# A change to a kernel

A Trainium2 kernel in raw Bass. Each change is traced through the code before it is run; then its result is given, and at the end why.

## The inputs

From the reference program:

~~~python
D_MODEL = 1024
BATCH = 1
SEQ = 256
DEPTH = 2
D_MIX = D_MODEL
HG_HEADS = 4
HG_DK = 64
HG_DV = 64
HG_QK = HG_HEADS * HG_DK
HG_W = HG_HEADS * HG_DV
GD_HEADS = 4
GD_DK = 128
GD_DV = 128
GD_QK = GD_HEADS * GD_DK
GD_W = GD_HEADS * GD_DV
RG_W = D_MIX - HG_W - GD_W
RG_BLOCKS = 4
RG_BD = RG_W // RG_BLOCKS
RG_C = 8.0
CONV_W = 4
D_FF = 2816
CHUNK = 64
EPS = 1e-6
SPLIT_SIZES = (HG_QK, HG_QK, HG_W, HG_W, GD_QK, GD_QK, GD_W, GD_W, GD_HEADS, GD_HEADS, RG_W, RG_W)
SPLIT_POINTS = tuple(int(p) for p in np.cumsum(SPLIT_SIZES)[:-1])
N_IN = int(sum(SPLIT_SIZES))
DEPTH_2 = 1
PLE_DIM = 256
RET_HEADS = 4
RET_QK_DIM = 256
RET_V_DIM = 512
RET_CHUNK = 128
RET_ROPE_BASE = 10000.0
DIL_GROUPS = ((128, 1), (512, 4), (2048, 16))
DIL_SLOTS = 8
DIL_HEAD_DIM = 64
DIL_BLOCK = 128
ROPE_THETA = 500000.0
ROPE_DIM = DIL_HEAD_DIM // 4
D_FF_2 = 4 * D_MODEL
RET_QK_W = RET_HEADS * RET_QK_DIM
RET_V_W = RET_HEADS * RET_V_DIM
DIL_HEADS = len(DIL_GROUPS) * DIL_SLOTS
def setup_inputs(seed=0):
    out = dict(first_inputs(seed))
    for name, value in second_inputs(seed + 1).items():
        if name != "x":
            out[name + "_2"] = value
    return out
def setup_inputs(seed=0):
    import zlib
    import numpy as np
    out = dict(_drawn_inputs(seed))
    spreads = {}
    factors = {'hg_norm_w': 4.696,
     'gd_norm_w': 3.373,
     'rg_br': 6.645,
     'rg_bi': 4.56,
     'norm_ffn2': 3.65,
     'b_gate_2': 8.0,
     'g_post_mix_2': 4.082,
     'g_pre_mlp_2': 12.963,
     'g_post_mlp_2': 19.656,
     'g_pre_ple_2': 33.549,
     'b_ple_gate_2': 64.0,
     'g_post_ple_2': 25.806}
    for name, (base, spread) in spreads.items():
        noise = np.random.default_rng([zlib.crc32(name.encode()), seed]).standard_normal(out[name].shape)
        drawn = base * np.exp(spread * noise) if base else spread * noise
        out[name] = jnp.asarray(drawn.astype(out[name].dtype))
    for name, factor in factors.items():
        out[name] = (out[name] * factor).astype(out[name].dtype)
    return out
~~~

## The kernel

This version passes the check below. Parts that the changes do not touch are left out, as marked.

~~~python
from contextlib import ExitStack
import numpy as np
import concourse.bass as bass
from concourse import mybir
ALU = mybir.AluOpType
ACT = mybir.ActivationFunctionType
AX = mybir.AxisListType
F32 = mybir.dt.float32
F32R = mybir.dt.float32r
I32 = mybir.dt.int32
P = 128
T = 256
NT = T // P
D = 1024
KD = D // P
DEPTH = 2
D_FF = 2816
PC = 256
PANEL = KD * PC
# ... lines 20 to 50 left out
def shape_constants():
# ... lines 52 to 77 left out
    for j in range(2):
        for window, dil in ((128, 1), (512, 4), (2048, 16)):
            dist = q + j * P - np.arange((j + 1) * P)[None, :]
            ok = (dist >= 0) & (dist % dil == 0) & (dist // dil <= window // dil)
            parts.append(np.where(ok, 0, -1e30))
    return c, decay.reshape(P, -1).astype(f), np.concatenate(parts, 1).astype(f)
def build(nc, ap, out, stop_at=None):
    ctx = ExitStack()
    with ctx:
        def sb(name, shape, dt=F32):
            return ctx.enter_context(nc.sbuf_tensor(name, shape, dt))
        sems = {}
        def sem(name):
            if name not in sems:
                sems[name] = ctx.enter_context(nc.semaphore(name))
            return sems[name]
# ... lines 94 to 101 stand in the diff
        u32 = sb("u32", [P, KD, T])
        sq = sb("sq", [P, KD, T])
        act_t = sb("act_t", [P, 2, 2 * T])
        hid = sb("hid", [P, 2, 2 * T])
        rstd = sb("rstd", [P, T])
        cols = sb("cols", [P, NCOL])
        cst = sb("cst", [P, NCONST])
        rg_w = sb("rg_w_sb", [P, DEPTH * 4 * P])
        gates_c = sb("gates_c", [8, T])
        small = sb("small", [P, 160])
        bias = sb("bias", [P, 2])
        one_row = sb("one_row", [P, P])
        arena = sb("arena", [P, 17450])
        acc = ctx.enter_context(nc.psum_tensor("acc", [P, KD * T], F32))
        colb = ctx.enter_context(nc.psum_tensor("colb", [P, 3, 2 * T], F32))
# ... lines 117 to 119 left out
        def tail(l):
            return [colb[:, (tail_c[l] + i) % 3, :] for i in (2, 0, 1)] + [aux[:, :]]
# ... lines 122 to 141 left out
        z = hid[:, :, :].rearrange("p a (b t) -> p (a b) t", t=T)
# ... lines 143 to 164 left out
        gt = [act_t[0:8, 0, 0:T], act_t[0:8, 0, T:2 * T], act_t[0:8, 1, 0:T], act_t[0:8, 1, T:2 * T]] + \
            [arena[0:8, A1 + T * i:A1 + T * i + T] for i in range(5)]
        de = sq[:, :, :].rearrange("p (s a) t -> p s (a t)", s=4)
        hg_scores = [colb[:, 0, :], colb[:, 1, :], colb[:, 2, :], aux[:, :]]
        hrs = act_t[:, 0, :]
# ... lines 170 to 188 left out
        dtok = arena[:, 9216:9216 + 8 * PC].rearrange("p (s j n) -> p s j n", s=2, j=NT)
# ... lines 190 to 192 left out
        ya = view(13568, KD, T)
        dmask = view(15616, 1, N_DIL)[:, 0, :]
        dcs = view(16768, 2, NT * DIL_HALF)
        dang = view(16800, 4, NT * DIL_HALF)
        drop = view(16864, 4, NT * 4 * DIL_HALF)[:, :, 0:NT * 4 * DIL_HALF]
        sga = view(0, KD, T)
        yb = view(2048, KD, T)
        gate_t = view(2048, KD, T)
        p32 = view(6144, 2, T)
        posc = small[:, 40:42]
        dmax = small[:, 48:64]
        drow = small[:, 64:80]
        drinv = small[:, 80:96]
# ... lines 206 to 234 stand in the diff
            schedule.append(("panel", r))
            return r
        def wide(w, c0, ready, dst):
            nonlocal n_col, n_act
            for half in range(2):
                get = (lambda kk, half=half: u_op(4 * half + kk))
                r = dict(p=len(panels), src=w[:, 4 * half:4 * half + 4, c0:c0 + 2 * PC], kt=KD // 2, nc=2 * PC, kind="W",
                         xop=get, ready=ready, half=half, c=n_col, by="act", dst=dst)
                panels.append(r)
                schedule.append(("panel", r))
            for m in range(NT):
                n_act += 1
                bank_users.append(("act", n_act))
                n_col += 1
            r["n"] = n_act
            return r
        def step(name, **more):
            schedule.append((name, dict(panel=len(panels), nx=count["x"], op=len(ops), **more)))
        def g_op(n_ops):
            def get(kk):
                return tuple(gained_chunk(t, n_ops, kk // 2)[:, kk % 2, :] for t in (op_hi, op_lo))
            return get
        def u_op(kk):
            return u_hi[:, kk, :], u_lo[:, kk, :]
        def fill(**more):
            count["fill"] += 1
            early[0] = EARLY
            early[1] = dict(n=count["fill"], panel=len(panels), ops=len(ops), **more)
# ... lines 263 to 272 left out
        def x_update(kind, **more):
            count["x"] += 1
            step("x_update", kind=kind, group=count["group"], **more)
            if kind in ("half", "whole"):
                acc_reader[0] = ("x_updated", 4 * count["x"])
            if kind == "post":
                count["normed"] += 1
                acc_reader[0] = ("acc_normed", count["normed"])
        def operand(src, ready):
            r = dict(r=len(ops), src=src, ready=ready)
            ops.append(r)
            return r
        def op_tiles(r):
            def get(kk):
                s = r["r"] % OP_SLOTS
                return op_hi[:, s, T * kk:T * kk + T], op_lo[:, s, T * kk:T * kk + T]
            return get
        def kpn(w):
            return w.rearrange("(k p) n -> p k n", p=P)
        def row_gemm_panel(w, i, r, first, last, base=None):
            if r is not None:
                ready = [("op_ready", r["r"] + 1)]
                r["panel"] = len(panels)
                get = op_tiles(r)
            else:
                ready = base[0]
                get = (lambda kk, i=i: base[1](2 * i + kk))
            if first and acc_reader[0]:
                ready = ready + [acc_reader[0]]
            panel(kpn(w)[:, 2 * i:2 * i + 2, :], 2, D, "row", get, ready, first=first, last=last)
            if last:
                count["group"] += 1
        def ffn(layer, gain, gate, up, down):
            f = pre_norm(gain, KD * layer)
# ... lines 307 to 313 stand in the diff
                if (layer, i, gain) == (0, 2, "norm_ffn1"):
# ... lines 315 to 321 stand in the diff
                    row_gemm_panel(down, i - 1, todo, i == 1, False)
                step("op_hi", r=r)
                todo = r
            step("op_lo", r=todo)
            row_gemm_panel(down, n - 1, todo, n == 1, True)
            x_update("half")
        def mixer(l):
            f = pre_norm("norm_mix", KD * l)
            w = kpn(ap["w_in"][l])
            ready = [("u_ready", 4 * f)]
            def cp(c0, n, kind, evac, by="act"):
                return panel(w[:, :, c0:c0 + n], KD, n, kind, u_op, ready, by=by, evac=evac)["n"]
            def y_operand(i, ready):
                r = operand(u32[:, 2 * i:2 * i + 2, :].rearrange("p a b -> p (a b)"), [ready])
# ... lines 336 to 338 left out
            def gd_panel(i):
                return cp(1024 + i * PC, PC, "A", ("copy", gd_in[:, 2 * i:2 * i + 2, 3:], 0))
            b = cp(RGX0, PC, "A", ("copy", rg_in[:, :, 3:], 0))
            e = gd_panel(0)
            for i in range(1, 6):
                n = gd_panel(i)
                if i == 1:
                    cp(GATES0, P, "A", ("copy", gt[0], 0, 8), by="dve")
# ... lines 347 to 355 left out
            d = cp(RGX0 + PC, PC, "A", ("gelu", rgate))
            step("gd_conv", l=l, i=5, evac=e)
            step("gd_ss", l=l)
            cp(256, PC, "A", ("sigmoid", hf))
            step("rg_gates", l=l)
            e = cp(0, PC, "A", ("silu", hq))
            step("spread", l=l)
            step("rg_scan", l=l, evac=d)
            cp(2560, PC, "A", ("silu", z[:, 0:2, :]))
            step("gd_scores", l=l)
            cp(768, PC, "A", ("silu", hgate))
# ... lines 367 to 371 left out
            e = cp(512, PC, "B", ("copy", hv, 0))
# ... lines 373 to 391 left out
            tail_c[l] = n_col
            ready = [("gd_orstd", 2 * l + 1)]
            e = cp(2560 + PC, PC, "A", ("silu", z[:, 2:4, :]))
# ... lines 395 to 409 left out
        def second_block():
# ... lines 411 to 415 left out
            w = kpn(ap["w_in_2"][0])
            ready = [("u_ready", 4 * f)]
            def cp(c0, kind, evac):
                return panel(w[:, :, c0:c0 + PC], KD, PC, kind, u_op, ready, by="act", evac=evac)["n"]
            step("ret_tables")
            for i in range(8):
                e = cp(i * PC, "A", ("copy", rqk[:, 2 * i:2 * i + 2, :], 0))
# ... lines 423 to 426 left out
            for i in range(4):
                e = wide(w, 2048 + 2 * i * PC, ready, rv[:, :, 2 * i * PC:2 * (i + 1) * PC])["n"]
            for i in range(8):
                e = cp(4096 + i * PC, "A", ("silu", rg[:, 2 * i:2 * i + 2, :]))
# ... lines 431 to 436 left out
            for h in range(RET_H):
# ... lines 438 to 445 left out
                for i in range(2):
# ... lines 447 to 449 left out
                    rs[h].append(r)
# ... lines 451 to 455 left out
            for i in range(6):
                r = wide(w, base + 2 * i * PC, ready, dtok[:, i % 2, :, :])
# ... lines 458 to 462 left out
            for i in range(3):
                e = wide(w, base + 3072 + 2 * i * PC, ready, av[:, :, 2 * i * PC:2 * (i + 1) * PC])["n"]
# ... lines 465 to 468 left out
            for i in range(4):
                r = panel(w[:, :, 10752 + i * PC:10752 + (i + 1) * PC], KD, PC, "A", u_op, [], by="act",
                          evac=("gate_bias", act_t[:, i % 2, :], "b_gate_2", 2 * i, i))
# ... lines 472 to 475 left out
            for i in range(2):
# ... lines 477 to 479 left out
                rs.append(r)
# ... lines 481 to 484 left out
            rs_dil = len(ops)
            rs = []
            for i in range(4):
                e = cp(11776 + i * PC, "A", ("gate_bias", sga[:, 2 * i:2 * i + 2, :], "b_gate_2", KD + 2 * i, None))
                step("mixed", i=i, evac=e, dil_op=rs_dil)
                r = operand(u32[:, 2 * i:2 * i + 2, :].rearrange("p a b -> p (a b)"), [("mixed_ready", i + 1)])
                step("op_hi", r=r)
                step("op_lo", r=r)
                rs.append(r)
            for i in range(4):
                row_gemm_panel(ap["w_o_2"][0], i, rs[i], i == 0, i == 3)
            n = norm_sum("acc")
            x_update("post", norm=n, gain="g_post_mix_2")
            if stop_at == "mix2":
                return
            step("load_p")
# ... lines 501 to 507 stand in the diff
                    step("op_hi", r=todo)
                    step("op_lo", r=todo)
                if i:
                    row_gemm_panel(ap["w_down_2"][0], i - 1, todo, i == 1, False)
                r = operand(hid[:, len(ops) % 2, :], [("hid_ready", i + 1)] + [("panel_used", len(panels) + 1)] * (i == 0))
                todo = r
                if i:
                    step("op_hi", r=r)
                    step("op_lo", r=r)
            row_gemm_panel(ap["w_down_2"][0], 15, todo, False, True)
# ... lines 518 to 526 left out
            for i in range(4):
                e = panel(kpn(ap["w_ple_gate_2"][0])[:, :, i * PC:(i + 1) * PC], KD, PC, "A", u_op,
                          [("u_ready", 4 * f)], by="act",
# ... lines 530 to 535 left out
        for i, (what, r) in enumerate(schedule):
            if what == "x_update":
# ... lines 538 to 541 left out
        def col_bank_free(eng, n):
            by, done = bank_users[n]
            eng.wait_ge(sem(f"{by}_evac"), done)
        def bank_done(eng, r, b):
            if b < 3:
                eng.wait_ge(sem("acc_bank"), 3 * (r["group"] - 1) + b + 1)
            else:
                eng.wait_ge(sem("panel_used"), r["panel"])
        def log1p(eng, link, o, e, s, q):
            link(eng.tensor_tensor(s, s, e, ALU.mult))
            link(eng.tensor_tensor(q, s, s, ALU.mult))
            link(eng.tensor_scalar(o, q, 2.0 / 17, 2.0 / 15, ALU.mult, ALU.add))
            for d in (13, 11, 9, 7, 5, 3, 1):
                link(eng.tensor_tensor(o, o, q, ALU.mult))
                link(eng.tensor_scalar(o, o, 2.0 / d, None, ALU.add))
            link(eng.tensor_tensor(o, o, s, ALU.mult))
        def angles(eng, link, ang, turns, o, part, shift_turns, shift):
            magic = 12582912.0
            tt, ts = eng.tensor_tensor, eng.tensor_scalar
            link(ts(turns, ang, 1.0 / (2 * np.pi), shift_turns, ALU.mult, ALU.add))
            link(ts(turns, turns, magic, None, ALU.add))
# ... lines 563 to 566 left out
            link(tt(o, o, ang, ALU.add))
            for c_ in (c2, c3):
                link(ts(part, turns, -c_, None, ALU.mult))
                link(tt(o, o, part, ALU.add))
            link(ts(o, o, shift, 3.1415925, ALU.add, ALU.min))
# ... lines 572 to 574 left out
        def _(sp):
# ... lines 576 to 579 left out
            for what, r in schedule:
                if what == "panel":
# ... lines 582 to 594 left out
        def _(pool):
# ... lines 596 to 605 left out
            def rg_scan(r):
# ... lines 607 to 612 left out
                link(ts(ra, rt, -1.0, 1.0, ALU.mult, ALU.add))
# ... lines 614 to 628 left out
            def rope(r):
                pool.wait_ge(sem("ret_sincos"), 1)
                pool.wait_ge(sem("act_evac"), r["evac"])
                s4, c4 = bc(csin, 1, 4), bc(ccos, 1, 4)
                a, b = sq[:, 0:4, :], sq[:, 4:8, :]
                for i in range(2):
# ... lines 635 to 641 left out
                    tt(x2, x2, a, ALU.add).then_inc(sem("roped"), 1)
# ... lines 643 to 657 left out
                   "load_p": load_p}
            for what, r in schedule:
                if what in run:
                    run[what](r)
        @block.tensor
        def _(pe):
            def mm(o, a, b, start=True, stop=True):
                return pe.matmul(o, a, b, start=start, stop=stop, skip_group_check=True)
            def gemm(r):
                p = r["p"]
                for name, v in r["ready"]:
# ... lines 669 to 675 stand in the diff
                wh = split_view(w_hi, r).rearrange("p (k n) -> p k n", k=r["kt"])
                wl = split_view(w_lo, r).rearrange("p (k n) -> p k n", k=r["kt"])
                if r["kind"] == "row":
                    order = [(kk, m) for kk in range(r["kt"]) for m in range(KD)]
                    if r["last"]:
                        order = [(kk, m) for b in range(4) for kk in range(r["kt"]) for m in (2 * b, 2 * b + 1)]
                    for kk, m in order:
                        xh, xl = r["xop"](kk)
                        o = acc[:, T * m:T * m + T]
                        m_ = slice(P * m, P * m + P)
                        mm(o, wh[:, kk, m_], xh, r["first"] and kk == 0 and m % 2 == 0, False)
                        mm(o, wh[:, kk, m_], xl, False, False)
                        last = mm(o, wl[:, kk, m_], xh, False, r["last"] and kk == r["kt"] - 1)
                        if r["last"] and kk == r["kt"] - 1 and m % 2 and m < KD - 1:
                            last.then_inc(sem("acc_bank"), 1)
                elif r["kind"] == "W":
                    for m in range(NT):
                        if r["half"] == 0:
                            col_bank_free(pe, r["c"] + m - 3)
                        o = colb[:, (r["c"] + m) % 3, :]
                        m_ = slice(P * m, P * m + P)
                        for kk in range(r["kt"]):
                            xh, xl = r["xop"](kk)
                            mm(o, xh[:, m_], wh[:, kk, :], r["half"] == 0 and kk == 0, False)
                            mm(o, xh[:, m_], wl[:, kk, :], False, False)
# ... lines 701 to 706 stand in the diff
                        for kk in range(r["kt"]):
                            xh, xl = r["xop"](kk)
                            if m == 0 and kk % 2 == 0 and r.get("gained"):
                                pe.wait_ge(sem("gained"), 4 * (r["gained"] - 1) + kk // 2 + 1)
                            if m == 0 and kk % 2 == 0 and u_ready:
                                pe.wait_ge(sem("u_ready"), u_ready - 3 + kk // 2)
                            m_ = slice(P * m, P * m + P)
                            if r["kind"] == "A":
                                trio = ((wh[:, kk, m_], xh), (wh[:, kk, m_], xl), (wl[:, kk, m_], xh))
                            else:
                                trio = ((xh[:, m_], wh[:, kk, :]), (xl[:, m_], wh[:, kk, :]), (xh[:, m_], wl[:, kk, :]))
                            for i, (a, b) in enumerate(trio):
                                last = mm(o, a, b, kk == 0 and i == 0, kk == r["kt"] - 1 and i == 2)
                last.then_inc(sem("panel_used"), 1)
            def norm_sum(r):
                if r["n"] == 1:
                    pe.wait_ge(sem("ones_set"), 1)
                for kk in range(KD):
                    if kk % 2 == 0:
                        pe.wait_ge(sem("sq_ready"), 4 * (r["n"] - 1) + kk // 2 + 1)
                    last = mm(aux[:, 0:T], ones, sq[:, kk, :], kk == 0, kk == KD - 1)
                last.then_inc(sem("norm_summed"), 1)
            def gd_ss(r):
                l = r["l"]
                pe.wait_ge(sem("gd_sq"), 4 * l + 4)
                for i in range(8):
                    last = mm(acc[:, T * i:T * i + T], ones, sq[:, i, :])
                last.then_inc(sem("gd_ss"), 1)
            def rg_gates(r):
# ... lines 736 to 740 left out
                for g in range(2):
                    for t in range(2):
                        w = rg_w[:, (l * 4 + g * 2 + t) * P:(l * 4 + g * 2 + t + 1) * P]
                        last = mm(bank[g][:, T * t:T * t + T], w, xc[:, t, :])
                last.then_inc(sem("rg_gates"), 1)
            def spread(r):
# ... lines 747 to 749 left out
                for i in range(8):
                    mm(acc[:, T * i:T * i + T], k("sel", P * i, P, 8), gates_c[:, :])
# ... lines 752 to 754 left out
            def gd_scores(r):
# ... lines 756 to 758 left out
                for j in range(NT):
                    for h in range(GD_H):
                        kj = qkv[:, 4 + h, P * j:P * j + P]
                        mm(bank[j][:, P * h:P * h + P], kj, kj)
                        last = mm(bank[2 + j][:, P * h:P * h + P], kj, qkv[:, h, P * j:P * j + P])
# ... lines 764 to 771 left out
            def gd_y(r):
                l, i = r["l"], r["i"]
                for j in range(NT):
                    pe.wait_ge(sem("gd_x"), 14 * l + 2 * i + j + 1)
                    for h in range(GD_H):
                        s = slice(P * h, P * h + P)
                        last = mm(bank[j][:, s], ntm[:, j, s], xi[:, j, s])
                    last.then_inc(sem("gd_y"), 1)
            def gd_z(r):
                l, i = r["l"], r["i"]
                for j in range(NT):
                    pe.wait_ge(sem("gd_y_copied"), 12 * l + 2 * (i - 1) + j + 1)
                    for h in range(GD_H):
                        s = slice(P * h, P * h + P)
                        if i < 6:
                            mm(bank[j][:, s], xt[:, j, s], yl[:, j, s])
                        last = mm(bank[2 + j][:, s], yl[:, j, s], xt[:, j, s])
                    last.then_inc(sem("gd_z"), 1)
            def hg_level(r):
                l, n = r["l"], r["n"]
                if n == 0:
                    pe.wait_ge(sem("act_evac"), r["evac"])
# ... lines 794 to 797 left out
                for par in range(2):
                    rows = slice(64 * par, 64 * par + 64)
                    b = hg_scores[2 * (n % 2) + par]
                    for ch in range(2):
                        if n == 0:
                            e = de[rows, 0, T * ch:T * ch + T]
                            last = mm(b[:, P * ch:P * ch + P], e[:, 0:P], e[:, P:T])
                            continue
                        for j in range(NT):
# ... lines 807 to 810 left out
                            last = mm(b[:, (2 * ch + j) * P:(2 * ch + j + 1) * P], a, q)
                last.then_inc(sem("hg_scores"), 1)
            def hg_out(r):
                l = r["l"]
                pe.wait_ge(sem("hg_copied"), 9 * l + 9)
                for par in range(2):
                    for ch in range(2):
                        h = 2 * ch + par
                        o = tail(l)[0][64 * par:64 * par + 64, T * ch:T * ch + T]
                        mm(o[:, 0:P], hv[:, 0, 64 * h:64 * h + 64], hat[:, par, 2 * ch, :])
                        mm(o[:, P:T], hv[:, 0, 64 * h:64 * h + 64], hax[:, par, P * ch:P * ch + P], True, False)
                        last = mm(o[:, P:T], hv[:, 1, 64 * h:64 * h + 64], hat[:, par, 2 * ch + 1, :], False, True)
# ... lines 823 to 832 left out
            def gd_chunks(r):
                l = r["l"]
                hs = [slice(P * h, P * h + P) for h in range(GD_H)]
                def new_values(j, b):
                    pe.wait_ge(sem("gd_r"), 2 * l + j + 1)
                    for h in range(GD_H):
                        last = mm(tail(l)[b][:, hs[h]], xt[:, j, hs[h]], rr[:, h, :])
# ... lines 840 to 842 left out
                mm(tail(l)[1], head_ones, sq[:, 0:2, :].rearrange("p a b -> p (a b)")).then_inc(sem("hg_sum"), 1)
                pe.wait_ge(sem("gd_vs"), l + 1)
                for h in range(GD_H):
                    last = mm(tail(l)[0][:, hs[h]], ktok[:, h, :], vs[:, h, :])
                last.then_inc(sem("gd_state"), 1)
                pe.wait_ge(sem("gd_state_copied"), l + 1)
                for h in range(GD_H):
                    last = mm(tail(l)[1][:, hs[h]], qkv[:, 4 + h, P:T], st[:, h, :])
# ... lines 851 to 853 left out
                for h in range(GD_H):
                    o = tail(l)[(2, 0)[h // 2]][:, T * (h % 2):T * (h % 2) + T]
                    mm(o[:, 0:P], vn[:, 0, hs[h]], sc[:, 0, hs[h]])
                    mm(o[:, P:T], vn[:, 1, hs[h]], sc[:, 1, hs[h]], True, False)
                    last = mm(o[:, P:T], st[:, h, :], eq[:, h, :], False, True)
                    if h % 2:
                        last.then_inc(sem("gd_o"), 1)
            def gd_norm(r):
                for i in range(2):
                    pe.wait_ge(sem("gd_osq"), 2 * r["l"] + i + 1)
                    for h in range(2 * i, 2 * i + 2):
                        last = mm(tail(r["l"])[(1, 3)[i]][:, T * (h % 2):T * (h % 2) + T], ones, sq[:, 4 + h, :])
                    last.then_inc(sem("gd_osum"), 1)
            def ret_scores(r):
                h = r["h"]
                if h == 0:
                    pe.wait_ge(sem("roped"), 2)
                    pe.wait_ge(sem("act_evac"), r["evac"])
                for s0, n, at in ((0, T, 0), (P, P, T)):
                    for i in range(2):
                        last = mm(aux[:, at:at + n], rqk[:, 8 + 2 * h + i, s0:s0 + P], rqk[:, 2 * h + i, s0:T], i == 0, i == 1)
                last.then_inc(sem("ret_scores"), 1)
            def ret_values(r):
# ... lines 877 to 881 left out
                for i in range(4):
                    o = colb[:, i // 2, T * (i % 2):T * (i % 2) + T]
                    e = slice(RET_V * h + P * i, RET_V * h + P * i + P)
                    mm(o, rv[:, 0, e], pr[:, 0:T], True, False)
                    last = mm(o[:, P:T], rv[:, 1, e], pr[:, T:T + P], False, True)
                last.then_inc(sem("ret_y"), 1)
            def ret_norm(r):
# ... lines 889 to 892 left out
                for i in range(4):
                    last = mm(colb[:, 2, 0:T], ones, sq[:, i, :], i == 0, i == 3)
                last.then_inc(sem("ret_sum"), 1)
            def dil_turn(r):
# ... lines 897 to 900 left out
                for j in range(NT):
                    d = dtok[:, i // 2 % 2, j, PC * (i % 2):PC * (i % 2) + PC]
# ... lines 903 to 905 left out
            def dil(r):
                pe.wait_ge(sem("dil_turn_copied"), 12)
                pe.wait_ge(sem("act_evac"), r["evac"])
                pe.wait_ge(sem("ya_ready"), 1)
                def scores(a):
                    rows = slice(64 * (a % 2), 64 * (a % 2) + 64)
                    if a:
                        pe.wait_ge(sem("dil_masked"), a)
                    for j in range(NT):
                        for g in range(DIL_G):
# ... lines 916 to 918 left out
                            last = mm(o, qt[rows, t, P * j:P * j + P], kt_[rows, t, 0:n])
                    last.then_inc(sem("dil_scores"), 1)
                def turn(a):
# ... lines 922 to 924 left out
                    for g in range(DIL_G):
                        for b, at in enumerate((P * g, 3 * P + T * g, 3 * P + T * g + P)):
                            i = 3 * g + b
                            last = pe.transpose(colb[:, i // 4, P * (i % 4):P * (i % 4) + P], ds_[a % 2][:, at:at + P], ident)
                    last.then_inc(sem("dil_p_turned"), 1)
                def values(a):
                    pe.wait_ge(sem("dil_pt"), a + 1)
                    for j in range(NT):
                        o = (bank[3] if j == 0 else aux)[:, 64 * a:64 * a + 64]
                        for g in range(DIL_G):
                            v = slice(64 * (8 * g + a), 64 * (8 * g + a) + 64)
                            for s in range(j + 1):
                                last = mm(o, dp[:, P * (3 * g + j + s):P * (3 * g + j + s + 1)], av[:, s, v],
# ... lines 938 to 952 left out
            run = {"panel": gemm, "norm_sum": norm_sum, "gd_ss": gd_ss, "rg_gates": rg_gates,
# ... lines 954 to 957 left out
            for what, r in schedule:
                if what in run:
                    run[what](r)
        @block.scalar
        def _(act):
# ... lines 963 to 967 left out
            def split_hi(r):
                p = r["p"]
                act.wait_ge(sem(f"raw_loaded{p % RAW_SLOTS}"), 16 * (p // RAW_SLOTS + 1))
                if p >= SPLIT_SLOTS:
                    act.wait_ge(sem("panel_used"), p - SPLIT_SLOTS + 1)
# ... lines 973 to 979 left out
            def act_t_free(n):
                if n >= 2:
                    name, v = ops[n - 2]["ready"][0]
                    act.wait_ge(sem(name), v)
            n_wide = [0]
            def wide_out(r):
# ... lines 986 to 990 left out
                for m in range(NT):
                    if m == 0:
                        act.wait_ge(sem("wide_first"), n_wide[0])
                    else:
                        act.wait_ge(sem("panel_used"), r["p"] + 1)
                    act.activation(r["dst"][:, m, :], colb[:, (r["c"] + m) % 3, :], ACT.Copy).then_inc(sem("act_evac"), 1)
            def panel(r):
                split_hi_to(r["p"] + 1)
                if r.get("scaled"):
                    fill(r["fill"], r["half"])
                    split_hi_to(r["p"] + 2)
                if r["kind"] == "W":
                    wide_out(r)
# ... lines 1004 to 1009 stand in the diff
                    act.wait_ge(sem("panel_used"), r["p"] + 1)
                src = colb[:, r["c"] % 3, :]
                src2 = src.rearrange("p (a b) -> p a b", b=T)
                what = r["evac"]
                if what[0] == "silu_h":
                    act_t_free(what[1])
                    ins = act.activation(act_t[:, what[1] % 2, :], src, ACT.Silu)
                elif what[0] == "relu":
                    act_t_free(what[1])
                    ins = act.activation(act_t[:, what[1] % 2, :], src, ACT.Relu)
                elif what[0] == "gate_bias":
                    if what[4] is not None and what[4] >= 2:
                        act.wait_ge(sem("ya_gated"), what[4] - 1)
                    for m in range(2):
                        dst = what[1] if len(what[1].shape) == 3 else what[1].rearrange("p (a b) -> p a b", b=T)
                        ins = act.activation(dst[:, m, :], src2[:, m, :], ACT.Sigmoid, bias=c(what[2], what[3] + m))
                else:
                    fn = {"copy": ACT.Copy, "gelu": ACT.Gelu_apprx_tanh, "sigmoid": ACT.Sigmoid, "silu": ACT.Silu}[what[0]]
                    ins = act.activation(what[1], src2, fn)
                ins.then_inc(sem("act_evac"), 1)
# ... lines 1030 to 1032 left out
            def norm_sum(r):
                for b in range(4):
                    s = slice(2 * b, 2 * b + 2)
# ... lines 1036 to 1041 left out
                    elif r["src"] == "acc":
# ... lines 1043 to 1048 left out
                    if r["src"] == "x" and r["next"] == "fill":
                        act.wait_ge(sem("xg_ready"), 4 * r["fill"] + b + 1)
                        if b == 3:
                            act.wait_ge(sem("panel_used"), r["panel"])
                        act.activation(gained_chunk(op_hi, r["op"], b), u32[:, s, :], ACT.Copy).then_inc(sem("g_hi_ready"), 1)
                if r["next"] == "fill":
                    split_hi_to(r["panel"] + (r["n"] > 1))
                act.wait_ge(sem("norm_summed"), r["n"])
                rstd_from(rstd[:, :], aux[:, 0:T], 1.0 / D).then_inc(sem("rstd_ready"), 1)
            def fill(r, half):
                for i in (2 * half, 2 * half + 1):
                    act.wait_ge(sem("u32_ready"), 4 * (r["n"] - 1) + i + 1)
                    act.activation(u_hi[:, 2 * i:2 * i + 2, :], u32[:, 2 * i:2 * i + 2, :], ACT.Copy)\
                        .then_inc(sem("u_hi_ready"), 1)
            def op_hi_(r):
                r = r["r"]
                for name, v in r["ready"]:
                    act.wait_ge(sem(name), v)
                if r["r"] >= OP_SLOTS:
                    act.wait_ge(sem("panel_used"), ops[r["r"] - OP_SLOTS]["panel"] + 1)
# ... lines 1069 to 1071 left out
                act.activation(op_hi[:, r["r"] % OP_SLOTS, :], src, ACT.Copy).then_inc(sem("op_hi_ready"), 1)
# ... lines 1073 to 1083 left out
            def gd_conv(r):
                l, i = r["l"], r["i"]
                act.wait_ge(sem("gd_conv"), 2 * (6 * l + i + 1))
                s = slice(2 * i, 2 * i + 2)
                act.activation(qkv[:, s, :], qkv[:, s, :], ACT.Silu).then_inc(sem("gd_silu"), 1)
# ... lines 1089 to 1150 left out
            def gd_norm(r):
                l = r["l"]
                for i in range(2):
                    s = slice(2 * i, 2 * i + 2)
# ... lines 1155 to 1165 left out
            def ret_values(r):
                h = r["h"]
                act.wait_ge(sem("ret_y"), h + 1)
                if h >= 2:
                    act.wait_ge(sem("op_ready"), r["op"] - 2)
                link(act.activation(ry[h % 2].rearrange("p a b -> p (a b)"), colb[:, 0:2, :].rearrange("p a b -> p (a b)"), ACT.Copy))
                act.activation(sq[:, 0:4, :], ry[h % 2], ACT.Square).then_inc(sem("ret_sq"), 1)
            def ret_norm(r):
# ... lines 1174 to 1177 left out
                rstd_from(rstd[:, :], colb[:, 2, 0:T], 1.0 / RET_V).then_inc(sem("ret_r_ready"), 1)
# ... lines 1179 to 1186 left out
            def dil(r):
                for a in range(DIL_S):
# ... lines 1189 to 1199 left out
                    act.activation(dp, colb[:, :, :].rearrange("p a b -> p (a b)")[:, 0:9 * P], ACT.Copy)\
                        .then_inc(sem("dil_pt"), 1)
            run = {"panel": panel, "norm_sum": norm_sum, "op_hi": op_hi_, "setup": setup, "gate_rows": gate_rows,
# ... lines 1203 to 1206 left out
            for what, r in schedule:
                if what in AHEAD + ("gate_rows", "gd_conv", "rg_gates", "gd_chunks"):
                    split_hi_to(r["panel"] + 1)
                if what in run:
                    run[what](r)
        @block.vector
        def _(dve):
# ... lines 1214 to 1216 left out
                ins.then_inc(sem("dve_chain"), 1)
                dve.wait_ge(sem("dve_chain"), chain[0])
            normed = [0]
            tt, ts, stt = dve.tensor_tensor, dve.tensor_scalar, dve.scalar_tensor_tensor
            def split_lo(r):
                p = r["p"]
                dve.wait_ge(sem("w_hi_ready"), p + 1)
                tt(split_view(w_lo, r), raw[:, p % RAW_SLOTS, 0:r["kt"] * r["nc"]],
                   split_view(w_hi, r).bitcast(F32), ALU.subtract).then_inc(sem("w_lo_ready"), 1)
            n_lo = [0]
            def split_lo_to(p):
# ... lines 1228 to 1238 stand in the diff
                    dve.wait_ge(sem("rstd_ready"), r["norm"])
                if r.get("scaled") or r["by"] == "dve":
                    dve.wait_ge(sem("panel_used"), r["p"] + 1)
                if r.get("scaled"):
                    s = src[:, 0:T * max(r["nc"] // P, 1)].rearrange("p (a t) -> p a t", t=T)
                    tt(s, s, bc(rstd[:, :], 1, r["nc"] // P), ALU.mult).then_inc(sem("scaled"), 1)
                    split_lo_to(r["p"] + 2)
                if r["by"] != "dve":
                    return
                if r.get("scaled"):
                    dve.wait_ge(sem("scaled"), r["scaled"])
                what = r["evac"]
                if what[0] == "h":
                    n = what[1]
                    dve.wait_ge(sem("act_evac"), what[2])
                    if n >= 2:
                        dve.wait_ge(sem("op_hi_ready"), n - 1)
                        dve.wait_ge(sem("op_ready"), n - 1)
                    tt(hid[:, n % 2, :], act_t[:, n % 2, :], src, ALU.mult).then_inc(sem("dve_evac"), 1)
                else:
                    dve.tensor_copy(what[1], src[0:what[3], 0:T]).then_inc(sem("dve_evac"), 1)
                    dve.wait_ge(sem("dve_evac"), r["n"])
            def relu2(r):
                dve.wait_ge(sem("act_evac"), r["evac"])
                n = r["r"]
                dve.wait_ge(sem("op_hi_ready"), n - 1)
                dve.wait_ge(sem("op_ready"), n - 1)
                tt(hid[:, n % 2, :], act_t[:, n % 2, :], act_t[:, n % 2, :], ALU.mult).then_inc(sem("hid_ready"), 1)
            def op_lo_(r):
                r = r["r"]
                dve.wait_ge(sem("op_hi_ready"), r["r"] + 1)
# ... lines 1270 to 1273 left out
                tt(op_lo[:, s, :], src, op_hi[:, s, :].bitcast(F32), ALU.subtract).then_inc(sem("op_ready"), 1)
# ... lines 1275 to 1278 left out
            def g_lo_(r, b):
                dve.wait_ge(sem("g_hi_ready"), 4 * (r["n"] - 1) + b + 1)
                s = slice(2 * b, 2 * b + 2)
# ... lines 1282 to 1294 left out
            def fill(r, half):
                dve.wait_ge(sem("rstd_ready"), r["norm"])
                dve.wait_ge(sem("panel_used"), r["panel"])
                for i in range(2 * half, 2 * half + 3):
                    if i < 2 * half + 2:
                        s = slice(2 * i, 2 * i + 2)
                        tt(u32[:, s, :], u32[:, s, :], bc(rstd[:, :], 1, 2), ALU.mult).then_inc(sem("u32_ready"), 1)
                    if i > 2 * half:
                        dve.wait_ge(sem("u_hi_ready"), 4 * (r["n"] - 1) + i)
                        s = slice(2 * i - 2, 2 * i)
                        tt(u_lo[:, s, :], u32[:, s, :], u_hi[:, s, :].bitcast(F32), ALU.subtract).then_inc(sem("u_ready"), 1)
            update = [None]
            def x_update(r):
                def chunk(b):
                    s = slice(2 * b, 2 * b + 2)
                    if r["kind"] in ("half", "whole"):
                        bank_done(dve, r, b)
                        ins = stt(x[:, s, :], bank[b].rearrange("p (a t) -> p a t", t=T),
                                  0.5 if r["kind"] == "half" else 1.0, x[:, s, :], ALU.mult, ALU.add)
                    elif r["kind"] == "final":
                        for i in (2 * b, 2 * b + 1):
                            ins = stt(x[:, i, :], x[:, i, :], c("norm_final", i), rstd[:, :], ALU.mult, ALU.mult)
                    else:
                        ins = tt(x[:, s, :], x[:, s, :], u32[:, s, :], ALU.add)
                    ins.then_inc(sem("x_updated"), 1)
                    dve.wait_ge(sem("x_updated"), 4 * (r["nx"] - 1) + b + 1)
                if r["kind"] not in ("half", "whole"):
                    dve.wait_ge(sem("rstd_ready"), r["norm"])
                if r["kind"] in ("post", "post_gated"):
                    for i in range(KD):
                        src = acc[:, T * i:T * i + T] if r["kind"] == "post" else gate_t[:, i, :]
                        ins = stt(u32[:, i, :], src, c(r["gain"], i), rstd[:, :], ALU.mult, ALU.mult)
                    if r["kind"] == "post":
# ... lines 1328 to 1344 left out
            def setup_rest(r):
                dve.wait_ge(sem("setup_e"), 1)
                ts(neg_a, small[0:8, 34:36], -1.0, None, ALU.mult)
                link(ts(small[:, 132:136], small[:, 36:40], 2.0, None, ALU.add))
# ... lines 1349 to 1351 left out
                link(tt(sp4, small[:, 120:124], small[:, 124:128], ALU.add))
                link(ts(sp4, sp4, 4.0, None, ALU.mult))
                e0, e1 = small[:, 112:114], small[:, 114:116]
                link(tt(small[:, 116:118], e0, e1, ALU.add))
# ... lines 1356 to 1359 left out
                link(tt(e1, e0, e1, ALU.add))
                link(tt(lbv[:, 2:4], e1, e0, ALU.subtract))
                link(ts(omlb, lbv, -1.0, 1.0, ALU.mult, ALU.add))
            def gate_rows(r):
# ... lines 1364 to 1367 left out
                ts(g[2], g[0], c("dt_rows", l, 1, 8), None, ALU.add).then_inc(sem("gates_z"), 1)
            def gate_rcp(r):
                dve.wait_ge(sem("gates_e"), r["l"] + 1)
                link(ts(gt[8], gt[4], 2.0, None, ALU.add))
                dve.reciprocal(gt[6], gt[8]).then_inc(sem("gates_rcp"), 1)
            def gate_cum(r):
# ... lines 1374 to 1377 left out
                link(stt(g[5], g[2], 0.0, g[5], ALU.max, ALU.add))
                link(ts(g[5], g[5], neg_a[:, l:l + 1], None, ALU.mult))
                for j in range(NT):
                    s = slice(P * j, P * j + P)
                    ins = dve.tensor_tensor_scan(g[6][:, s], one_row[0:8, :], g[5][:, s], 0.0, ALU.mult, ALU.add)
                link(ins)
                link(ts(g[7], g[6], k("sel_g", 0, 1, 8), None, ALU.mult))
                stt(gates_c[:, :], g[1], k("sel_beta", 0, 1, 8), g[7], ALU.mult, ALU.add).then_inc(sem("gates_ready"), 1)
# ... lines 1386 to 1410 left out
            def rg_conv(r):
                l = r["l"]
                dve.wait_ge(sem("act_evac"), r["evac"])
                conv("rg_xc", xc, rg_in, lambda tap, t: c("rg_conv_w", 8 * l + 2 * tap + t), lambda t: c("rg_conv_b", 2 * l + t))
            def gd_conv(r):
                l, i = r["l"], r["i"]
                dve.wait_ge(sem("act_evac"), r["evac"])
# ... lines 1418 to 1429 left out
            def rg_end(r):
# ... lines 1431 to 1435 left out
                dve.wait_ge(sem("act_evac"), r["evac"])
# ... lines 1437 to 1470 left out
            def hg_prep(r):
                l = r["l"]
                dve.wait_ge(sem("act_evac"), r["evac"])
# ... lines 1474 to 1553 left out
            def gd_out(r):
                l = r["l"]
                for i in range(2):
                    s = slice(2 * i, 2 * i + 2)
                    if i:
                        dve.wait_ge(sem("act_evac"), r["evac"])
# ... lines 1560 to 1577 left out
            def ya_(r):
                dve.wait_ge(sem("panel_used"), r["panel"])
                dve.tensor_copy(ya.rearrange("p a b -> p (a b)"), acc[:, :]).then_inc(sem("ya_ready"), 1)
                dve.wait_ge(sem("ya_ready"), 1)
            def dil_rope(r):
                i = r["i"]
                dve.wait_ge(sem("dil_sincos"), 1)
                dve.wait_ge(sem("act_evac"), r["evac"])
# ... lines 1586 to 1626 left out
            def gate_ya(r):
                i = r["i"]
                dve.wait_ge(sem("act_evac"), r["evac"])
                s = ya[:, 2 * i:2 * i + 2, :].rearrange("p a b -> p (a b)")
                tt(s, s, act_t[:, i % 2, :], ALU.mult).then_inc(sem("ya_gated"), 1)
            def yb_(r):
                dve.wait_ge(sem("panel_used"), r["panel"])
# ... lines 1634 to 1636 left out
            def mixed(r):
                i = r["i"]
                s = slice(2 * i, 2 * i + 2)
                dve.wait_ge(sem("act_evac"), r["evac"])
# ... lines 1641 to 1643 left out
                if i < 2:
                    dve.wait_ge(sem("op_hi_ready"), r["dil_op"])
                    dve.wait_ge(sem("op_ready"), r["dil_op"])
                tt(u32[:, s, :], yb[:, s, :], ya[:, s, :], ALU.add).then_inc(sem("mixed_ready"), 1)
            def ple(r):
                dve.wait_ge(sem("act_evac"), r["evac"])
                dve.wait_ge(sem("panel_used"), r["panel"])
# ... lines 1651 to 1709 left out
~~~

## The check

Each version is built for the chip and then run in the instruction-level simulator with its race detector on. The run must end, and the outputs must be finite and agree with the reference within bounds. A version can fail by a data race, a semaphore race, a deadlock, NaN or inf, wrong values, a read of memory that it has not written, or a refusal by the build. The simulator fills memory that was never written with NaN and refuses most reads of bytes that still belong to an earlier tile.

## Change 1, to the kernel above

~~~diff
--- before.py
+++ after.py
@@ -94,8 +94,8 @@
         raw = sb("raw", [P, RAW_SLOTS, PANEL])
         w_hi = sb("w_hi", [P, SPLIT_SLOTS, PANEL], F32R)
         w_lo = sb("w_lo", [P, SPLIT_SLOTS, PANEL], F32R)
-        u_hi = sb("u_hi", [P, KD, T], F32R)
-        u_lo = sb("u_lo", [P, KD, T], F32R)
+        u_hl = sb("u_hl", [P, 2, KD, T], F32R)
+        u_hi, u_lo = u_hl[:, 0, :, :], u_hl[:, 1, :, :]
         op_hi = sb("op_hi", [P, OP_SLOTS, 2 * T], F32R)
         op_lo = sb("op_lo", [P, OP_SLOTS, 2 * T], F32R)
         x = sb("x", [P, KD, T])
@@ -206,29 +206,35 @@
         dneg = small[:, 96:112]
         schedule, panels, ops = [], [], []
         bank_users = []
-        n_col = n_act = n_dve = n_row = 0
+        n_col = n_act = n_dve = n_row = n_sum = 0
         count = {"norm": 0, "fill": 0, "x": 0, "normed": 0, "group": 0}
         early = [0, None]
         n_scaled = [0]
         acc_reader = [None]
         def panel(src, kt, ncols, kind, xop, ready, **more):
-            nonlocal n_col, n_act, n_dve, n_row
+            nonlocal n_col, n_act, n_dve, n_row, n_sum
             r = dict(p=len(panels), src=src, kt=kt, nc=ncols, kind=kind, xop=xop, ready=ready, **more)
             if kind != "row" and early[0]:
+                r["kind"] = "A"
                 n_scaled[0] += 1
                 r.update(xop=g_op(early[1]["ops"]), ready=[], gained=count["fill"] if early[0] == EARLY else None, scaled=n_scaled[0],
                          norm=count["norm"], fill=early[1], half=EARLY - early[0])
                 early[0] -= 1
             if kind != "row":
                 r["c"] = n_col
-                n_col += 1
+                n_col += 2 if r["kind"] == "S" else 1
                 if r["by"] == "act":
                     n_act += 1
                     r["n"] = n_act
                 else:
                     n_dve += 1
                     r["n"] = n_dve
-                bank_users.append((r["by"], r["n"]))
+                if r["kind"] == "S":
+                    r["sum"] = n_sum
+                    bank_users.extend([("sum", n_sum + 1), ("sum", n_sum + 2)])
+                    n_sum += 2
+                else:
+                    bank_users.append((r["by"], r["n"]))
             else:
                 n_row += 1
             panels.append(r)
@@ -307,7 +313,7 @@
             n = D_FF // PC
             todo = None
             for i in range(n):
-                g = panel(kpn(gate)[:, :, i * PC:(i + 1) * PC], KD, PC, "A", u_op, [("u_ready", 4 * f)],
+                g = panel(kpn(gate)[:, :, i * PC:(i + 1) * PC], KD, PC, "S", u_op, [("u_ready", 4 * f)],
                           by="act", evac=("silu_h", len(ops)))
                 if (layer, i, gain) == (0, 1, "norm_ffn1"):
                     step("setup")
@@ -315,7 +321,7 @@
                     step("setup_rest")
                 if i:
                     step("op_lo", r=todo)
-                u = panel(kpn(up)[:, :, i * PC:(i + 1) * PC], KD, PC, "A", u_op, [], by="dve",
+                u = panel(kpn(up)[:, :, i * PC:(i + 1) * PC], KD, PC, "S", u_op, [], by="dve",
                           evac=("h", len(ops), g["n"]))
                 r = operand(hid[:, len(ops) % 2, :], [("dve_evac", u["n"])])
                 if i:
@@ -501,7 +507,7 @@
             f = pre_norm("g_pre_mlp_2", 0)
             todo = None
             for i in range(16):
-                panel(kpn(ap["w_up_2"][0])[:, :, i * PC:(i + 1) * PC], KD, PC, "A", u_op,
+                panel(kpn(ap["w_up_2"][0])[:, :, i * PC:(i + 1) * PC], KD, PC, "S", u_op,
                       [("u_ready", 4 * f)], by="act", evac=("relu", len(ops)))
                 step("relu2", r=len(ops), evac=n_act)
                 if i == 1:
@@ -669,7 +675,7 @@
                     if name != "u_ready":
                         pe.wait_ge(sem(name), v)
                 u_ready = dict(r["ready"]).get("u_ready")
-                if r["kind"] not in ("row", "W") and r["c"] >= 3:
+                if r["kind"] in ("A", "B") and r["c"] >= 3:
                     col_bank_free(pe, r["c"] - 3)
                 pe.wait_ge(sem("w_hi_ready"), p + 1)
                 pe.wait_ge(sem("w_lo_ready"), p + 1)
@@ -701,6 +707,19 @@
                             last = mm(o, xl[:, m_], wh[:, kk, :], False, r["half"] == 1 and kk == r["kt"] - 1)
                         if r["half"] == 1 and m == 0:
                             last.then_inc(sem("wide_first"), 1)
+                elif r["kind"] == "S":
+                    for m in range(2):
+                        if r["c"] + m >= 3:
+                            col_bank_free(pe, r["c"] + m - 3)
+                        o = colb[:, (r["c"] + m) % 3, :]
+                        m_ = slice(P * m, P * m + P)
+                        for kk in range(KD):
+                            if m == 0 and kk % 2 == 0 and u_ready:
+                                pe.wait_ge(sem("u_ready"), u_ready - 3 + kk // 2)
+                            mm(o.rearrange("p (a t) -> p a t", t=T), wh[:, kk, m_], u_hl[:, :, kk, :], kk == 0, False)
+                            last = mm(o[:, 0:T], wl[:, kk, m_], u_hi[:, kk, :], False, kk == KD - 1)
+                        if m == 0:
+                            last.then_inc(sem("first_tile"), 1)
                 else:
                     for m in range(max(r["nc"] // P, 1)):
                         o = colb[:, r["c"] % 3, T * m:T * m + T]
@@ -1004,6 +1023,11 @@
                     return
                 if r["kind"] == "row" or r["by"] != "act":
                     return
+                if r["kind"] == "S":
+                    act.wait_ge(sem("sum_evac"), r["sum"] + 2)
+                    t = act_t[:, r["evac"][1] % 2, :]
+                    act.activation(t, t, ACT.Silu if r["evac"][0] == "silu_h" else ACT.Relu).then_inc(sem("act_evac"), 1)
+                    return
                 if r.get("scaled"):
                     act.wait_ge(sem("scaled"), r["scaled"])
                 else:
@@ -1228,11 +1252,37 @@
                 while n_lo[0] <= min(p, n_panels - 1):
                     split_lo(panels[n_lo[0]])
                     n_lo[0] += 1
+            n_first = [0]
+            def add_parts(r):
+                what, n = r["evac"], r["evac"][1]
+                up = what[0] == "h"
+                if n >= 2 and up:
+                    dve.wait_ge(sem("op_hi_ready"), n - 1)
+                    dve.wait_ge(sem("op_ready"), n - 1)
+                elif n >= 2:
+                    name, v = ops[n - 2]["ready"][0]
+                    dve.wait_ge(sem(name), v)
+                t = (hid if up else act_t)[:, n % 2, :]
+                n_first[0] += 1
+                for m in range(2):
+                    if m == 0:
+                        dve.wait_ge(sem("first_tile"), n_first[0])
+                    else:
+                        dve.wait_ge(sem("panel_used"), r["p"] + 1)
+                    o = colb[:, (r["c"] + m) % 3, :]
+                    dve.tensor_reduce(t[:, T * m:T * m + T], o.rearrange("p (a t) -> p t a", t=T), AX.X, ALU.add).then_inc(sem("sum_evac"), 1)
+                if up:
+                    dve.wait_ge(sem("sum_evac"), r["sum"] + 2)
+                    dve.wait_ge(sem("act_evac"), what[2])
+                    tt(t, act_t[:, n % 2, :], t, ALU.mult).then_inc(sem("dve_evac"), 1)
             def panel(r):
                 split_lo_to(r["p"] + 1)
                 if r.get("scaled"):
                     fill(r["fill"], r["half"])
                 if r["kind"] in ("row", "W"):
+                    return
+                if r["kind"] == "S":
+                    add_parts(r)
                     return
                 src = colb[:, r["c"] % 3, :]
                 if r.get("scaled"):
~~~

### Trace

1. The hunks in order.
   - Allocation: `u_hl [P, 2, KD, T]` replaces `u_hi` and `u_lo`, which become slices of it. Total bytes are equal.
   - `panel()`: new kind "S" takes two column numbers, two `bank_users` entries on `sum`, and counter `n_sum`. An early (scaled) panel is forced back to "A".
   - `ffn` gate and up panels, and the 16 `w_up_2` panels, become "S".
   - PE `gemm`: the generic bank wait is limited to "A" and "B". A new "S" branch writes two colb banks and increments `first_tile`.
   - ACT `panel`: an in-place Silu or Relu on `act_t` after `sum_evac`.
   - DVE: `add_parts` reduces PSUM into `act_t` or `hid`, increments `sum_evac`, and for up multiplies into `hid`.

2. The slice `u_hl[:, 0, :, :]` is [P, 8, 256] F32R. Its writers, `act.activation(u_hi[:, 2*i:2*i+2, :] ...)` and `tt(u_lo[:, s, :], ...)`, index it as before. Both halves of chunk i are complete at `u_ready`, because DVE first waits `u_hi_ready` and then writes `u_lo`. The "S" branch waits `u_ready - 3 + kk // 2` before kk = 0, 2, 4, 6, so the paired read at kk has both writers behind it. The up panel has `ready=[]`, but it follows its gate panel on PE. If the gate was early, are the fills still covered? With two early panels per fill, gate and up at i = 0 are both "A" on `g_op`, and the next gate carries `("u_ready", 4 * f)`. That closes it.

3. Matmul shapes. The moving operand `u_hl[:, :, kk, :]` is [P, 2, 256], with partition in dim 0 and element steps after it. It gives 512 columns, the limit for one bank in the Trainium skill's PSUM page. The output `o.rearrange("p (a t) -> p a t", t=T)` is one 2 KiB bank with equal shape. Stationary `wh[:, kk, m_]` is 128 x 128. Both inputs are F32R, as in the passing "W" panels, which also have 512 moving columns.

4. Accumulation flags. At kk = 0 the 512-column matmul starts and sets all columns. The next one, `o[:, 0:T]` with start False, adds. For kk = 1..7 both add. The left half ends as wh·u_hi + wl·u_hi and the right half as wh·u_lo; their sum is the old trio. The right half never receives stop. The PSUM page states that `last_mm` has no observable effect on hardware. `skip_group_check=True` is set, and `ret_values` likewise leaves `o[:, 0:P]` without a stop in the passing kernel. Numerically it closes.

5. Bank numbering. Take an "S" panel with c = 10: tiles go to banks 1 and 2, and users 10 and 11 are `("sum", s+1)` and `("sum", s+2)`. The next has c = 12: tile 0 in bank 0 waits user 9, and tile 1 in bank 1 waits user 10, which is the first sum of the preceding panel. DVE increments `sum_evac` for m = 0 and then m = 1, so value s+1 names exactly that read. "A" after "S" waits the sum through `col_bank_free(pe, r["c"] - 3)`. "S" after "A" waits `act_evac` or `dve_evac`; each "S" panel still increments its own one of those once, so `n_act` and `n_dve` remain true. At the start c + m < 3 skips the wait on virgin banks.

6. Can DVE read a bank that PE writes? The m = 0 read waits `first_tile`, attached to the last matmul of tile 0. The TensorE page says matmuls complete in program order, so the whole bank is done. PE is then in bank c+1, a different one. The m = 1 read waits `panel_used` p+1. `n_first` counts "S" panels in schedule order on DVE, as PE does. No collision is found.

7. The reduce: input [P, 256, 2] from PSUM, `AX.X` over the two, output [P, 256] in fp32 SBUF. It has one PSUM input and a legal dtype. Column t gives left[t] + right[t]; tiles m = 0 and 1 land at 0:256 and 256:512, the layout `src` had before.

8. `act_t` reuse. For gate n >= 2, DVE waits `ops[n - 2]["ready"][0]`, which is `dve_evac` of the up product that read that slot. That product had itself waited `act_evac`, so the in-place ACT write is complete too. For relu it is `hid_ready` of n-2, after `relu2` read the slot. Both increments precede on DVE's own queue. ACT waits `sum_evac >= r["sum"] + 2`, both reduces of this panel, then writes in place and increments `act_evac`, which `relu2` and the up multiply await. The first ops of a block take the wait of an older op, already met.

9. `hid` reuse. The reduce writes `hid[n % 2]` after `op_hi_ready` and `op_ready` reach n-1, so op n-2 has been read by ACT and DVE. The write now comes before `act_evac`, but that wait protected `act_t`, not `hid`. The multiply reads `t` after `sum_evac` r["sum"]+2, so the same-engine read-after-write has its semaphore, as the VectorE page demands.

10. Is there a cycle? DVE now blocks on the gate panel, where it used to return. At i = 2 the PE order is gate 2, up 2, row(1). Gate 2 needs row(0), whose `op_ready` came from `op_lo` in iteration 1, before up 1. Gate 2 tile 1 needs up 1's first sum, already behind on DVE. DVE first does `split_lo_to(p + 1)`, which needs ACT's `split_hi_to(p + 1)`; ACT performs that before its new wait on `sum_evac`. Up 2 tile 1 needs gate 2's first sum, issued before DVE reaches up 2. ACT's `op_hi` for op i waits `dve_evac` of up i, which needs the gate Silu earlier on ACT. The last trip, i = 10, then `op_lo` and row(10), adds nothing. In the relu loop, panel i needs `hid_ready` of i-2, and `relu2` needs `op_hi` and `op_lo` of n-2, all earlier. No cycle.

11. The column phase shifts. With two early panels an FFN takes 42 columns instead of 22. `tail(l)` follows `tail_c[l]`, so it shifts along. `hg_scores` is fixed, but at n = 0 `hg_level` waits `act_evac` of the last hv panel, and the later z panel waits `gd_orstd`. In `ret_values`, `ret_norm` and `dil` the colb banks are fixed and several waits are left out. Visible ones such as `act_evac` at `r["evac"]` and `dil_pt` before `values` do not depend on the phase. The two layers already entered the mixer at different phases (22 and 59 mod 3). No printed line breaks.

12. Forecast. No certain fault was found. The riskiest new access is DVE's read of tile 0 while PE fills tile 1; `dve.wait_ge(sem("first_tile"), n_first[0])` together with the bank rotation closes it. What remains is the phase shift against unprinted colb waits, and two more semaphores. A pass is expected.

Verdict before the run: it passes the check (chance of passing: 83 in 100).

### Result

The version passed the check. It also gave the right result on a Trainium2 chip.

## Why change 1 passed

A near version deadlocked:

~~~text
DeadlockException: Deadlock detected!
simulate(): machine quiescent with 33 timeline(s) still parked — deadlock:
  core 0 I-1221: parked on SemWait { wait: SyncWait { sync_type: semaphore, id: 126, ant_name: Some("act_evac"), wait_mode: sem_ge_imm, wait_value: Some(142), wait_reg: None }, receive_overhead_ns: 12 }
  core 0 I-14606: parked on SemWait { wait: SyncWait { sync_type: semaphore, id: 139, ant_name: Some("sum_evac"), wait_mode: sem_ge_imm, wait_value: Some(2), wait_reg: None }, receive_overhead_ns: 8 }
[cut]
~~~

From that version to this one:

~~~diff
--- before.py
+++ after.py
@@ -710,5 +710,6 @@
                 elif r["kind"] == "S":
                     for m in range(2):
-                        col_bank_free(pe, r["c"] + m - 3)
+                        if r["c"] + m >= 3:
+                            col_bank_free(pe, r["c"] + m - 3)
                         o = colb[:, (r["c"] + m) % 3, :]
                         m_ = slice(P * m, P * m + P)
~~~

The weak point is the start of the column rotation. PE waits for the reader of the column three earlier, through `bank_users[n]`. For the first three columns there is no such reader. This version keeps them out with `if r["c"] + m >= 3:` in the "S" branch; "A" and "B" panels have their own test `r["c"] >= 3`.

The near version calls `col_bank_free(pe, r["c"] + m - 3)` unguarded. At c + m = 0, 1 or 2 the index is -3, -2 or -1, and Python then takes an entry from the end of the finished list. PE would wait for one of the last evacuations of the whole program before the first FFN has run.

The message fits: I-1221 is parked on `act_evac` 142, and I-14606 on `sum_evac` 2, the value ACT awaits for the "S" panel with `sum` 0 (`r["sum"] + 2`). The engines are not named, but the value 142 points to index -1. With two FFNs in each of two layers, the printed panels by "act" come to 4 · 11 + 2 · 14 + 70 = 142, so the last entry of `bank_users` is `("act", 142)`. The first "S" panel follows two early "A" panels, so its c is 2 and its first wait is on index -1. The deciding rule is Python's negative indexing, read from the code.

After the start, each "S" tile registers its own `("sum", ...)` value, and the reduces are ordered behind `first_tile` and `panel_used`, so later bank reuse is covered.

The trace in hindsight. The forecast was right. Step 5 decided it: "At the start c + m < 3 skips the wait on virgin banks" names the guard that the near version lacks, though step 12 ranks another access as riskiest.

Step 11's "(22 and 59 mod 3)" rests on the unprinted layer loop. 59 is 22 + 15 printed mixer panels + 22, one FFN between the mixers; with two FFNs, as the name `norm_ffn1` suggests and the count to `act_evac` 142 requires, it is 81. Its 42 columns recounts: 2 + 20 · 2. So the 59 is a false count, but the step's point stands: 22 and 81 leave 1 and 0 mod 3, so the layers did enter the mixer at different phases.

The pass settles, for the runs made, step 11's doubt over the unprinted `colb` waits and step 12's over two more semaphores.

To carry over. When a new panel kind takes over a wait that looks back a fixed number of entries in a Python list, check that its first trips keep the lower-bound guard, because a negative index silently picks a wait from the end of the program.
